# A change to a kernel

A Trainium2 kernel in Tile. Each change is traced through the code before it is run; then its result is given, and at the end why.

## The inputs

From the reference program:

~~~python
D_MODEL = 2048
BATCH = 1
SEQ = 256
DEPTH = 1
ATT_HEADS = 8
ATT_KV_HEADS = 2
HEAD_DIM = 128
IDX_HEADS = 8
IDX_DIM = 64
TOPK_MAX = 256
Q_BLOCK = 128
ROPE_THETA = 10000.0
ATT_SCALE = HEAD_DIM ** -0.5
IDX_SCALE = (IDX_HEADS * IDX_DIM) ** -0.5
HG_HEADS = 8
HG_KEY_DIM = 128
HG_VAL_DIM = 128
HG_CHUNK = 64
N_GROUPS = 4
EXPERTS_PER_GROUP = 8
N_EXPERTS = N_GROUPS * EXPERTS_PER_GROUP
EXPERT_FF = D_MODEL // 4
EPS = 1e-6
IN_SPLITS = (ATT_HEADS * HEAD_DIM, ATT_KV_HEADS * HEAD_DIM, ATT_KV_HEADS * HEAD_DIM,
             IDX_HEADS * IDX_DIM, IDX_DIM, IDX_HEADS,
             HG_HEADS * HG_KEY_DIM, HG_HEADS * HG_KEY_DIM, HG_HEADS * HG_VAL_DIM, HG_HEADS * HG_VAL_DIM,
             D_MODEL, D_MODEL)
IN_WIDTH = sum(IN_SPLITS)
kernel_name = 'hybrid_dsa_hgrn2_hmoe_block'
_first_inputs = setup_inputs
_narrow_inputs = setup_inputs
~~~

The reference program's inputs, by name, type and shape:

~~~text
x: float32 [1, 256, 2048]
c: float32 [1, 2048]
positions: int32 [1, 256]
w_ada: float32 [1, 2048, 12288]
b_ada: float32 [1, 12288]
g_norm1: float32 [1, 2048]
w_in: float32 [1, 2048, 10312]
g_head: float32 [1, 8, 128]
hg_lower_bounds: float32 [2, 1024]
w_attn_up: float32 [1, 1024, 2048]
w_hgrn_up: float32 [1, 1024, 2048]
w_out: float32 [1, 2048, 2048]
g_norm2: float32 [1, 2048]
w_router_group: float32 [1, 2048, 4]
b_router_group: float32 [1, 4]
w_router_expert: float32 [1, 2048, 32]
b_router_expert: float32 [1, 32]
w_exp_gate: float32 [1, 32, 2048, 512]
w_exp_up: float32 [1, 32, 2048, 512]
w_exp_down: float32 [1, 32, 512, 2048]
g_final: float32 [2048]
~~~

## The kernel

This version passes the check below. Parts that the changes do not touch are left out, as marked.

~~~python
from contextlib import ExitStack
import numpy as np
import concourse.bass as bass
from concourse import mybir
F32 = mybir.dt.float32
F32R = mybir.dt.float32r
I32 = mybir.dt.int32
AF = mybir.ActivationFunctionType
OP = mybir.AluOpType
AX = mybir.AxisListType
PSUM = bass.MemoryType.PSUM
D = 2048
S = 256
KT = D // 128
EPS = 1e-6
ATT_SCALE = 128 ** -0.5
IDX_SCALE = 512 ** -0.5
TOPK = 64
NEG = -1.0e30
LOWEST = -3.0e38
TAKEN = -3.3e38
C_HQ, C_HF, C_HI, C_HOG, C_GA, C_GH = 2120, 3144, 4168, 5192, 6216, 8264
N_EXP, CAP, FF = 32, 64, 512
FIRST_GROUPS = ((0, 2), (2, 2), (4, 4), (8, 4), (12, 4))
FIRST_DVE = (2, 3)
FIRST_HALVES = 1
FIRST_STEPS, PRODUCT_STEPS = 2, 1
ADA_SKIP = 6
ADA_MODES = "PPDDDDDDDDDDDDDD"
ADA_UNITS = []
for _b in range(0, 16, 2):
    _u = [(_b + i, q) for i in range(2) for q in range(4)]
    ADA_UNITS += _u if ADA_MODES[_b] == ADA_MODES[_b + 1] else sorted(_u, key=lambda x: x[1])
OUT_CHUNKS = tuple((512 * i, 512) for i in range(4))
GATE2_ROWS = ((), (), (0, 1), (2, 3))
FIRST_COLS = [(0, 512), (512, 512), (1024, 512), (1536, 292), (1828, 292), (2120, 512), (2632, 512),
              (C_HF, 512), (C_HI, 512), (C_HF + 512, 512), (C_HI + 512, 512)][:7 + 2 * FIRST_HALVES]
GATHERS = (2, 2) + (4,) * 7
DOWN_CHUNKS = OUT_CHUNKS
LAST_CHUNKS = DOWN_CHUNKS[:3] + ((1536, 256), (1792, 256))
R2, XG = 7, 22
def _two_pi():
    parts, rest = [], 2 * np.pi
    for _ in range(2):
        m, e = np.frexp(rest)
        p = float(np.ldexp(np.floor(m * 4096), e - 12))
        parts.append(p)
        rest -= p
    return parts + [float(np.float32(rest))]
TWO_PI = _two_pi()
K_ID, K_IOTA, K_KEEP = 0, 128, 192
K_U, K_V, K_SU, K_NC, K_INV, K_CH, K_N = 192, 320, 448, 576, 704, 800, 802
def constants():
    k = np.zeros((128, K_N), np.float32)
    i = np.arange(128)
    same = (i[:, None] // 64) == (i[None, :] // 64)
# ... lines 57 to 87 left out
PLACES = {}
# ... lines 89 to 92 left out
def packed(arrays):
    out = {n: np.empty(size, np.float32) for n, size in _end.items()}
    for (name, j, c, n), (_, off, shape) in PLACES.items():
        m = shape[1]
        w = arrays[name][0, 128 * j:128 * (j + m), c:c + n].reshape(m, 128, n)
        out[name][off:off + 128 * m * n] = w.transpose(1, 0, 2).reshape(-1)
    for name in ("w_exp_gate", "w_exp_up"):
        out[name] = np.ascontiguousarray(arrays[name][0].reshape(N_EXP, 4, 4, 128, FF).transpose(0, 1, 3, 2, 4))
    out["w_exp_down"] = np.ascontiguousarray(
        arrays["w_exp_down"][0].reshape(N_EXP, 4, 128, 4, 512).transpose(0, 3, 2, 1, 4))
    return out
class Block:
    def __init__(self, nc, tc, a):
        self.nc, self.tc, self.a = nc, tc, a
        with ExitStack() as ctx:
            self.ctx = ctx
            self.cst = ctx.enter_context(tc.tile_pool(name="cst", bufs=1))
            self.big = ctx.enter_context(tc.tile_pool(name="big", bufs=1))
            self.psum = ctx.enter_context(tc.tile_pool(name="ps", bufs=1, space=PSUM))
            self.n = 0
            self.sec = "a"
            with tc.tile_pool(name="dense", bufs=1, reuse_waits="tile") as self.dn:
# ... lines 115 to 120 left out
            with tc.tile_pool(name="moe", bufs=1, reuse_waits="tile") as self.moe:
                self.experts()
    def name(self, s):
        self.n += 1
        return f"{self.sec}_{s}{self.n}"
    def t8(self, shape, dt=F32):
        return self.big.tile(shape, dt, name=self.name("t8"), tag="t8", bufs=8)
    def t2(self, shape, dt=F32, tag="t2"):
        return self.dn.tile(shape, dt, name=self.name("t2"), tag=tag, bufs=25)
    def t1(self, shape, dt=F32):
        return self.dn.tile(shape, dt, name=self.name("t1"), tag="t1", bufs=6)
    def sm(self, shape, dt=F32):
        n = int(np.prod(shape[1:]))
        return self.dn.tile(shape, dt, name=self.name("sm"), tag="sm" if n <= 32 else "smm", bufs=40 if n <= 32 else 8)
    def keep(self, shape, dt=F32):
        return self.cst.tile(shape, dt, name=self.name("c"))
    def keepd(self, shape, dt=F32):
        return self.dn.tile(shape, dt, name=self.name("d"))
    def step(self, n=1):
        sec = self.sec
        for _ in range(n):
            while self.side:
                try:
                    next(self.side[0])
                    break
                except StopIteration:
                    self.side.pop(0)
        self.sec = sec
    def acc(self):
        return self.psum.tile([128, 512], F32, name=self.name("acc"), tag="acc", bufs=4)
    def misc(self):
        return self.psum.tile([128, 512], F32, name=self.name("ps"), tag="misc", bufs=3)
    def adabank(self):
        return self.psum.tile([128, 512], F32, name=self.name("ada"), tag="ada", bufs=1)
    def unit(self, key):
        array, off, shape = PLACES[key]
        t = self.big.tile(shape, F32, name=self.name("u"), tag="ring", bufs=4)
        n = int(np.prod(shape[1:]))
        self.nc.sync.dma_start(t.rearrange("p a b -> p (a b)"),
                               self.a[array][off:off + 128 * n].rearrange("(p n) -> p n", n=n))
        return t
    def rsqrt(self, v, n):
# ... lines 163 to 168 left out
        t, u = self.sm([128, 32]), self.sm([128, 32])
        for third in (True, False):
            nc.vector.tensor_mul(t[:, :n], y, v)
            nc.vector.tensor_mul(t[:, :n], t[:, :n], y)
            if third:
# ... lines 174 to 176 left out
                nc.vector.scalar_tensor_tensor(y, t[:, :n], 1.0, y, op0=OP.add, op1=OP.mult)
            else:
                nc.vector.tensor_scalar(t[:, :n], t[:, :n], -0.5, 1.5, op0=OP.mult, op1=OP.add)
                nc.vector.tensor_mul(y, y, t[:, :n])
        return y
    def mean_eps(self, ss, n):
        v = self.sm([128, 32])
        self.nc.vector.tensor_scalar(v[:, :ss.shape[-1]], ss, 1.0 / n, EPS, op0=OP.mult, op1=OP.add)
        return v[:, :ss.shape[-1]]
    def split_psum(self, ps, hi, lo, scale=1.0):
        nc = self.nc
        nc.scalar.activation(hi, ps, AF.Copy, scale=scale)
        if scale == 1.0:
            nc.vector.tensor_sub(lo, ps, hi.bitcast(F32))
        else:
            nc.vector.scalar_tensor_tensor(lo, ps, scale, hi.bitcast(F32), op0=OP.mult, op1=OP.subtract)
    def split_w(self, raw, n):
        nc = self.nc
        m = raw.shape[1]
        hi = self.dn.tile([128, m, n], F32R, name=self.name("wr"), tag="wr", bufs=3)
        lo = self.dn.tile([128, m, n], F32R, name=self.name("wl"), tag="wl", bufs=3)
        nc.scalar.activation(hi, raw, AF.Copy)
        nc.vector.tensor_sub(lo, raw, hi.bitcast(F32))
        return hi, lo
    def product(self, src, nk, c0, n, left, ps):
        nc = self.nc
        m = 1024 // n
        for u in range(nk // (2 * m)):
            raw = self.unit((src, 2 * m * u, c0, n))
            for q in range(2):
                hi, lo = self.split_w(raw[:, m * q:m * q + m, :], n)
                for jj in range(m):
                    j = m * (2 * u + q) + jj
# ... lines 210 to 214 left out
    def three(self, out, lr, ll, hi, lo, start, stop):
        mm = self.nc.tensor.matmul
        mm(out, lr, hi, start=start, stop=False)
        mm(out, lr, lo, start=False, stop=False)
        mm(out, ll, hi, start=False, stop=stop)
    def prepare(self):
# ... lines 221 to 225 left out
        crow = self.dn.tile([16, 128], F32, name="crow")
# ... lines 227 to 229 left out
        for t in range(2):
            x = self.t8([128, D])
            nc.sync.dma_start(x, a["x"][0, t * 128:(t + 1) * 128, :])
            self.xt.append(x)
        rows = self.dn.tile([128, 128], F32, name="rows")
# ... lines 235 to 238 left out
        grow = self.dn.tile([16, 128], F32, name="grow")
        q.dma_start(grow, a["g_final"].rearrange("(r f) -> r f", f=128))
        self.k, self.grow = k, grow
        self.ident = k[:, K_ID:K_ID + 128]
        self.U, self.V, self.SU, self.NC = [kd[:, i - K_KEEP:i - K_KEEP + 128] for i in (K_U, K_V, K_SU, K_NC)]
        self.inv = kd[:, K_INV - K_KEEP:K_INV - K_KEEP + 96]
# ... lines 245 to 251 left out
        ps = self.misc()
        nc.tensor.transpose(ps[:, :16], crow, self.ident[:16, :16])
        th = self.sm([128, 32])
        nc.scalar.activation(th[:, :16], ps[:, :16], AF.Tanh, scale=0.5)
        ca = self.keepd([128, 16])
        nc.vector.scalar_tensor_tensor(ca, th[:, :16], 1.0, ps[:, :16], op0=OP.add, op1=OP.mult)
# ... lines 258 to 267 left out
        ps = self.misc()
        nc.tensor.transpose(ps[:, :128], rows, self.ident)
        nc.vector.tensor_copy(cols, ps[:, :128])
        self.cols = cols
# ... lines 272 to 274 left out
    def first_norm(self):
        nc = self.nc
        self.yT = [self.t8([128, 8, 256]) for _ in range(2)]
        s1 = self.sm([128, 2])
        for t in range(2):
            ss = self.sm([128, 4])
            scr = self.misc()
            for c in range(4):
                nc.scalar.activation(scr, self.xt[t][:, c * 512:(c + 1) * 512], AF.Square, accum_out=ss[:, c:c + 1])
            nc.vector.tensor_reduce(s1[:, t:t + 1], ss, axis=AX.X, op=OP.add)
        r = self.rsqrt(self.mean_eps(s1, D), 2)
        for t in range(2):
            dg = self.t1([128, 128])
            nc.vector.tensor_scalar(dg, self.ident, r[:, t:t + 1], None, op0=OP.mult)
            for g in range(4):
# ... lines 290 to 314 left out
        ps = self.misc()
# ... lines 316 to 319 left out
        ps = self.misc()
# ... lines 321 to 323 left out
    def ada_columns(self, part, rhs):
        n, m = rhs.shape[-1], part.shape[-1] // 128
        ps = self.misc()
        for i in range(m):
            self.nc.tensor.matmul(ps[:, n * i:n * i + n], part[:, i * 128:(i + 1) * 128], rhs, start=True, stop=True)
        return ps[:, 0:m * n].rearrange("p (i r) -> p i r", r=n)
# ... lines 330 to 365 left out
    def gate_room(self, b):
        t = self.t2([128, 512])
        self.nc.gpsimd.memset(t, 0.0)
        c0 = (32 * 128, 80 * 128)[b // 12] + 512 * (b % 4)
        self.nc.gpsimd.dma_start(t[0:1, :], self.a["b_ada"][:, c0:c0 + 512])
        self.gates_in[b] = t
    def gate_rows(self, b, out):
        ps = self.misc()
        self.nc.tensor.matmul(ps, self.ones, self.gates_in[b], start=True, stop=True)
        self.nc.scalar.activation(out, ps, AF.Copy)
    def first_columns(self):
# ... lines 377 to 380 left out
        self.zi = [self.dn.tile([128, 584], F32, name=self.name("zi"), tag="zi", bufs=2) for _ in range(2)]
# ... lines 382 to 416 left out
        for g, (j0, nk) in enumerate(groups):
# ... lines 418 to 430 left out
            G = self.sm([128, nk, 2])
# ... lines 432 to 475 left out
    def forget(self, hh, z):
        nc = self.nc
        AB = []
# ... lines 479 to 484 left out
        A, B = AB
# ... lines 486 to 491 left out
    def left_h(self, j, t):
        s = slice(t * 128, (t + 1) * 128)
        return self.hr[j // 8][:, j % 8, s], self.hl[j // 8][:, j % 8, s]
# ... lines 495 to 534 left out
    def attention(self):
# ... lines 536 to 609 left out
        for t in range(2):
            nk = 128 * (t + 1)
            for g in range(2):
# ... lines 613 to 619 left out
                P = []
                for i2 in range(2):
# ... lines 622 to 628 left out
                    L = self.t2([128, 2, 256])
# ... lines 630 to 656 left out
    def dense_columns(self, c0):
        ps = [self.acc(), self.acc()]
        self.product("w_in", KT, c0, 512, self.left_h, ps)
        return ps
    def gate2(self, dst, ps, tmp):
        self.nc.scalar.activation(tmp, ps, AF.Tanh, scale=0.5)
        self.nc.vector.scalar_tensor_tensor(dst, tmp, 1.0, ps, op0=OP.add, op1=OP.mult)
    def middle_columns(self):
        self.sec = "hcol"
        nc, a = self.nc, self.a
        for hh in range(FIRST_HALVES, 2):
            self.forget(hh, self.dense_columns(C_HF + 512 * hh))
            ps = self.dense_columns(C_HI + 512 * hh)
            for t in range(2):
                v = self.t2([128, 512])
                nc.scalar.activation(v, ps[t], AF.Copy)
                self.v[t][hh] = v
        self.hog_columns()
# ... lines 675 to 677 left out
    def hog_columns(self):
        self.sec = "hog"
        nc, a = self.nc, self.a
        for hh in range(2):
            g = self.t2([128, 512])
            gh = a["g_head"].rearrange("o h v -> o (h v)")[:, hh * 512:(hh + 1) * 512]
            nc.gpsimd.dma_start(g, gh.to_broadcast([128, 512]))
            nc.vector.tensor_scalar(g, g, 0.5, None, op0=OP.mult)
            ps = self.dense_columns(C_HOG + 512 * hh)
# ... lines 687 to 691 left out
    def heads(self, x):
        return x.rearrange("p (h d) -> p h d", d=128)
    def hgrn(self):
# ... lines 695 to 699 left out
        for i in range(2):
            m = self.t2([128, 4, 128])
            nc.gpsimd.memset(m, 0.0)
            attm.append(m)
        self.yhT = [self.t8([128, 8, 256], F32R) for _ in range(2)]
        state = [None, None]
        late = []
        for hh in range(2):
            for t in range(2):
# ... lines 709 to 715 left out
                cum, rest, last = self.misc(), self.misc(), self.misc()
                mm(cum, self.U, lf, start=True, stop=True)
                mm(rest, self.V, lf, start=True, stop=True)
                for h in range(4):
                    mm(last[:, 2 * h:2 * h + 2], lf[:, h * 128:(h + 1) * 128], self.half, start=True, stop=True)
                qd, kd, ke = self.t2([128, 512]), self.t2([128, 512]), self.t2([128, 512])
                dec = self.sm([128, 4, 2])
                nc.scalar.activation(qd, cum, AF.Exp)
                nc.scalar.activation(kd, cum, AF.Exp, scale=-1.0)
                nc.scalar.activation(ke, rest, AF.Exp)
                nc.scalar.activation(dec, last[:, 0:8].rearrange("p (h c) -> p h c", c=2), AF.Exp)
# ... lines 727 to 731 left out
                T = []
                for src in (qd, kd):
                    ps = self.misc()
                    for h in range(4):
                        nc.tensor.transpose(ps[:, h * 128:(h + 1) * 128], src[:, h * 128:(h + 1) * 128], self.ident)
                    d = self.t2([128, 4, 128])
                    nc.scalar.activation(d, self.heads(ps), AF.Copy)
                    T.append(d)
                qdT, kdT = T
                ps = self.misc()
                for h in range(4):
                    mm(ps[:, h * 128:(h + 1) * 128], kdT[:, h, :], qdT[:, h, :], start=True, stop=True)
                am = attm[hh]
                nc.vector.copy_predicated(am, keepm[:, None, :].to_broadcast([128, 4, 128]), self.heads(ps))
                yield
                self.sec = "hgrn"
                o = self.misc()
                for h in range(4):
                    mm(o[:, h * 128:(h + 1) * 128], am[:, h, :], v[:, h * 128:(h + 1) * 128], start=h == 0,
                       stop=False, skip_group_check=True)
                for c in range(2):
                    rows = slice(64 * c, 64 * c + 64)
                    st = state[hh]
                    if st is not None:
                        for h in range(4):
                            mm(o[rows, h * 128:(h + 1) * 128], qdT[:, h, rows], st[:, h, :], start=False, stop=True,
                               skip_group_check=True)
                    if t == 1 and c == 1:
                        break
                    up = self.misc()
                    for h in range(4):
                        mm(up[:, h * 128:(h + 1) * 128], ke[rows, h * 128:(h + 1) * 128], v[rows, h * 128:(h + 1) * 128],
                           start=True, stop=True)
                    new = self.t2([128, 4, 128])
                    if st is None:
                        nc.vector.tensor_copy(new, self.heads(up))
                    else:
                        for h in range(4):
                            nc.vector.scalar_tensor_tensor(new[:, h, :], st[:, h, :], dec[:, h, c:c + 1],
# ... lines 771 to 774 left out
                on = self.t2([128, 4, 128])
                nc.scalar.activation(on, self.heads(o), AF.Copy)
                s2 = self.t1([128, 128])
                ss = self.sm([128, 4])
                for h in range(4):
                    nc.scalar.activation(s2, on[:, h, :], AF.Square, accum_out=ss[:, h:h + 1])
                r = self.rsqrt(self.mean_eps(ss, 128), 4)
                late.append((t, hh, on, r))
                yield
        for t, hh, on, r in late:
# ... lines 785 to 791 left out
            for h in range(4):
                nc.tensor.transpose(ps[:, h * 128:(h + 1) * 128], on[:, h, :], self.ident)
            s = slice(t * 128, (t + 1) * 128)
            self.split_psum(self.heads(ps), self.yhT[0][:, 4 * hh:4 * hh + 4, s], self.yhT[1][:, 4 * hh:4 * hh + 4, s])
            yield
    def spread(self, col, ps):
        nc = self.nc
        dg = self.t2([128, 512])
        for i in range(4):
            nc.vector.tensor_scalar(dg[:, i * 128:(i + 1) * 128], self.ident, col[:, i:i + 1], None, op0=OP.mult)
        nc.tensor.matmul(ps, self.ones, dg, start=True, stop=True)
    def gates(self):
        self.sec = "gate"
        self.sig = [[None] * 8 for _ in range(2)]
        for c in range(8):
            ps = self.dense_columns(C_GA + 512 * c)
            for t in range(2):
                g = self.t2([128, 512])
                self.nc.scalar.activation(g, ps[t], AF.Tanh, scale=0.5)
                self.sig[t][c] = g
    def left_of(self, pair):
        def left(j, t):
            s = slice(t * 128, (t + 1) * 128)
            return pair[0][:, j, s], pair[1][:, j, s]
        return left
    def left_m(self, j, t):
        s = slice(t * 128, (t + 1) * 128)
        return self.mT[j // 8][0][:, j % 8, s], self.mT[j // 8][1][:, j % 8, s]
    def merge(self):
        self.sec = "up"
        nc, a = self.nc, self.a
        self.sec = "up"
        self.mT = [[self.t8([128, 8, 256], F32R) for _ in range(2)] for _ in range(2)]
        for c in range(4):
            for k, (w, left) in enumerate((("w_attn_up", self.yaT), ("w_hgrn_up", self.yhT))):
# ... lines 827 to 831 left out
            for t in range(2):
# ... lines 833 to 835 left out
                for i in range(4):
                    nc.tensor.transpose(ps[:, i * 128:(i + 1) * 128], m[:, i * 128:(i + 1) * 128], self.ident)
                s = slice(t * 128, (t + 1) * 128)
                g, j = c // 2, 4 * (c % 2)
                self.split_psum(self.heads(ps), self.mT[g][0][:, j:j + 4, s], self.mT[g][1][:, j:j + 4, s], scale=0.5)
    def router_weights(self):
        nc, a = self.nc, self.a
        q = nc.sync
        wr = self.keepd([128, KT, 36])
        q.dma_start(wr[:, :, 0:4], a["w_router_group"][0].rearrange("(j p) e -> p j e", p=128))
        q.dma_start(wr[:, :, 4:36], a["w_router_expert"][0].rearrange("(j p) e -> p j e", p=128))
        br = self.keepd([128, 36])
        q.dma_start(br[:, 0:4], a["b_router_group"].to_broadcast([128, 4]))
        q.dma_start(br[:, 4:36], a["b_router_expert"].to_broadcast([128, 32]))
        self.wr, self.br = wr, br
        self.rev = self.keepd([128, 8])
        nc.vector.tensor_scalar(self.rev, self.k[:, K_IOTA:K_IOTA + 8], -1.0, 8.0, op0=OP.mult, op1=OP.add)
    def router_bias(self):
        nc = self.nc
        sh2, G2 = self.mod["sh2"], self.mod["sc2"]
        nc.vector.tensor_mul(G2, G2, self.cols[:, 112:128])
        tr = self.sm([128, 36])
        nc.vector.tensor_scalar(tr, self.wr[:, 0, :], sh2[:, 0:1], None, op0=OP.mult)
        for j in range(1, KT):
            nc.vector.scalar_tensor_tensor(tr, self.wr[:, j, :], sh2[:, j:j + 1], tr, op0=OP.mult, op1=OP.add)
        ps = self.misc()
        nc.tensor.matmul(ps[:, 0:36], self.ones, tr, start=True, stop=True)
        nc.vector.tensor_add(self.br, self.br, ps[:, 0:36])
        nc.vector.tensor_mul(self.wr, self.wr, G2[:, :, None].to_broadcast([128, KT, 36]))
    def project(self):
        self.sec = "out"
        nc, a = self.nc, self.a
        self.router_bias()
        self.x2 = [self.t8([128, D]) for _ in range(2)]
        self.gt2 = self.t8([128, D])
        chunks = OUT_CHUNKS
        ss = [self.sm([128, len(chunks)]) for _ in range(2)]
        rt = self.misc()
        for c, (c0, n) in enumerate(chunks):
            s = slice(c0, c0 + n)
            if c0 % 512 == 0:
                gt = self.t2([128, 512])
# ... lines 878 to 880 left out
            for i in GATE2_ROWS[c]:
                self.gate_rows(12 + i, self.gt2[:, 512 * i:512 * i + 512])
            x2 = []
            for t in range(2):
                x = self.t2([128, n])
                nc.gpsimd.dma_start(x, a["x"][0, t * 128:(t + 1) * 128, s])
                x2.append(self.x2[t][:, s])
                nc.vector.tensor_mul(x2[t], ps[t][:, :n], gt[:, c0 % 512:c0 % 512 + n])
                nc.vector.tensor_add(x2[t], x2[t], x)
                scr = self.t2([128, n])
                nc.scalar.activation(scr, x2[t], AF.Square, accum_out=ss[t][:, c:c + 1])
            for t in range(2):
                tp = self.misc()
                for i in range(n // 128):
                    nc.tensor.transpose(tp[:, i * 128:(i + 1) * 128], x2[t][:, i * 128:(i + 1) * 128], self.ident)
                xT = self.t2([128, n])
                if t:
                    nc.vector.tensor_copy(xT, tp[:, :n])
                else:
                    nc.scalar.activation(xT, tp[:, :n], AF.Copy)
                for i in range(n // 128):
                    nc.tensor.matmul(rt[:, 64 * t:64 * t + 36], xT[:, i * 128:(i + 1) * 128], self.wr[:, c0 // 128 + i, :],
                                     start=c == 0 and i == 0 and t == 0, stop=c == len(chunks) - 1 and i == n // 128 - 1,
                                     skip_group_check=True)
        rstd = self.keep([128, 2])
        v = self.sm([128, 2])
        for t in range(2):
            nc.vector.tensor_reduce(v[:, t:t + 1], ss[t], axis=AX.X, op=OP.add)
        r = self.rsqrt(self.mean_eps(v, D), 2)
        nc.vector.tensor_copy(rstd, r)
        self.rstd = rstd
        assert self.ada_i == 64
        self.route(rt)
    def route(self, rt):
        self.sec = "route"
        nc = self.nc
        V = nc.vector
        T = lambda n, m: self.sm([128, n, m])
        g, e = T(2, 4), T(8, 8)
        for t in range(2):
            for out, c0, n in ((e[:, 4 * t:4 * t + 4, :].rearrange("p g e -> p (g e)"), 4, 32), (g[:, t, :], 0, 4)):
                V.scalar_tensor_tensor(out, rt[:, 64 * t + c0:64 * t + c0 + n], self.rstd[:, t:t + 1], self.br[:, c0:c0 + n],
                                       op0=OP.mult, op1=OP.add)
        def first(v, r, n):
            mx, eq, m = T(r, 1), T(r, n), T(r, 1)
            V.tensor_reduce(mx, v, axis=AX.X, op=OP.max)
            V.tensor_tensor(eq, v, mx.to_broadcast([128, r, n]), op=OP.is_equal)
            V.tensor_mul(eq, eq, self.rev[:, None, 0:n].to_broadcast([128, r, n]))
            V.tensor_reduce(m, eq, axis=AX.X, op=OP.max)
            V.tensor_tensor(eq, eq, m.to_broadcast([128, r, n]), op=OP.is_equal)
            return mx, eq
        m1, o1 = first(e, 8, 8)
        gmax, og = first(g, 2, 4)
        e2 = T(8, 8)
        V.scalar_tensor_tensor(e2, o1, LOWEST, e, op0=OP.mult, op1=OP.add)
        eg = T(2, 4)
        V.tensor_sub(eg, g, gmax.to_broadcast([128, 2, 4]))
        nc.scalar.activation(eg, eg, AF.Exp)
        m2, o2 = first(e2, 8, 8)
        pg = T(2, 1)
        V.tensor_reduce(pg, eg, axis=AX.X, op=OP.add)
# ... lines 942 to 944 left out
        comb8 = self.comb.rearrange("p t (g e) -> p (t g) e", e=8)
        og1 = og.rearrange("p t g -> p (t g)")[:, :, None].to_broadcast([128, 8, 8])
        V.tensor_add(sel8, o1, o2)
        V.tensor_mul(sel8, sel8, og1)
# ... lines 949 to 952 left out
        V.tensor_scalar(den, ex, 1.0, None, op0=OP.add)
        d24 = den.rearrange("p (t g) o -> p t (g o)", t=2)
        V.tensor_mul(d24, d24, pg.to_broadcast([128, 2, 4]))
        V.reciprocal(den, den)
        V.tensor_mul(d24, d24, og)
        V.tensor_mul(comb8, o2, ex.to_broadcast([128, 8, 8]))
        V.tensor_add(comb8, comb8, o1)
        V.tensor_mul(comb8, comb8, den.to_broadcast([128, 8, 8]))
        pos = self.misc()
        su = self.SU
        nc.tensor.matmul(pos[:, 0:32], su, sel[:, 0, :], start=True, stop=True)
        nc.tensor.matmul(pos[:, 32:64], su, sel[:, 1, :], start=False, stop=False, skip_group_check=True)
        nc.tensor.matmul(pos[:, 32:64], self.ones, sel[:, 0, :], start=False, stop=True, skip_group_check=True)
        self.pos = self.keep([128, 2, 32])
        V.scalar_tensor_tensor(self.pos, pos[:, 0:64].rearrange("p (t e) -> p t e", t=2), 1.0, sel, op0=OP.add, op1=OP.mult)
        V.tensor_scalar(self.pos, self.pos, -1.0, None, op0=OP.add)
        self.over = self.keep([128, 2, 32])
        V.tensor_scalar(self.over, self.pos, float(CAP) - 0.5, None, op0=OP.is_gt)
        cnt = self.sm([128, 1])
        V.tensor_reduce(cnt, self.over.rearrange("p t e -> p (t e)"), axis=AX.X, op=OP.add)
        V.tensor_mul(self.over, self.over, self.comb)
        ps = self.misc()
        nc.tensor.matmul(ps[:, 0:1], self.ones, cnt, start=True, stop=True)
        self.flag = self.keep([128, 1], I32)
        V.tensor_copy(self.flag, ps[:, 0:1])
    def room(self, shape):
        tag, pool = self.ring_order[self.ring_i % len(self.ring_order)]
        self.ring_i += 1
        bufs = {"ring": 4, "t8": 8, "ring2": R2}[tag]
        return pool.tile(shape, F32, name=self.name("u"), tag=tag, bufs=bufs)
    def slot(self, src, shape):
        t = self.room(shape)
        if shape[2] == 512:
            self.nc.sync.dma_start(t.rearrange("p j f -> p (j f)"), src.rearrange("p j f -> p (j f)"))
        else:
            self.nc.sync.dma_start(t, src)
        return t
    def mt(self, shape, tag, bufs):
        return self.moe.tile(shape, F32, name=self.name(tag), tag=tag, bufs=bufs)
    def experts(self):
        self.sec = "moe"
        nc, a = self.nc, self.a
        V = nc.vector
        mm = nc.tensor.matmul
        self.ring_i = 0
        self.ring_order = [("ring", self.big)] * 4 + [("t8", self.big)] * 3 + [("ring2", self.moe)] * R2
        self.z = [self.t8([128, D]) for _ in range(2)]
        gt2 = self.gt2
        iota = self.k[:, K_IOTA:K_IOTA + CAP]
        wg, wu, wd = a["w_exp_gate"], a["w_exp_up"], a["w_exp_down"]
        waiting = None
        for g4, ge in enumerate(GATHERS):
            first = sum(GATHERS[:g4])
            P = []
            for t in range(2):
                p = self.mt([128, ge, CAP], "P", 4)
                for i in range(ge):
                    e = first + i
                    V.tensor_scalar(p[:, i, :], iota, self.pos[:, t, e:e + 1], self.rstd[:, t:t + 1], op0=OP.is_equal, op1=OP.mult)
                P.append(p.rearrange("p e s -> p (e s)"))
            xg = []
            if g4:
                self.gather(P, xg, KT)
            for pr in range(ge // 2):
                e0 = first + 2 * pr
                gT = []
                for i in range(2):
                    e = e0 + i
                    sl = slice((2 * pr + i) * CAP, (2 * pr + i + 1) * CAP)
                    gu = self.acc()
                    for u in range(4):
                        wgu = [self.slot(w[e, u], [128, 4, FF]) for w in (wg, wu)]
                        self.gather(P, xg, 4 * u + 4)
                        for jj in range(4):
                            j = 4 * u + jj
                            for k in range(2):
                                mm(gu[64 * k:64 * k + 64, :], xg[j][:, sl], wgu[k][:, jj, :], start=j == 0, stop=j == KT - 1,
                                   skip_group_check=True)
                    gs = self.mt([128, FF], "gu", 2)
                    V.tensor_copy(gs, gu)
                    ps = self.misc()
                    for f in range(4):
                        nc.tensor.transpose(ps[:, f * 128:(f + 1) * 128], gs[:, f * 128:(f + 1) * 128], self.ident)
                    v = ps.rearrange("p (f s) -> p f s", f=4)
                    si = self.mt([128, 4, CAP], "si", 2)
                    nc.scalar.activation(si, v[:, :, 0:CAP], AF.Silu)
                    h = self.mt([128, 4, CAP], "hT", 4)
                    V.tensor_mul(h, si, v[:, :, CAP:2 * CAP])
                    gT.append(h)
                ps = self.misc()
                for t in range(2):
                    p = self.mt([128, 2, CAP], "Pc", 4)
                    for i in range(2):
                        V.tensor_scalar(p[:, i, :], iota, self.pos[:, t, e0 + i:e0 + i + 1], self.comb[:, t, e0 + i:e0 + i + 1],
                                        op0=OP.is_equal, op1=OP.mult)
                    nc.tensor.transpose(ps[:, t * 128:(t + 1) * 128], p.rearrange("p e s -> p (e s)"), self.ident)
                sc = self.mt([128, 256], "S", 2)
                nc.scalar.activation(sc, ps[:, 0:256], AF.Copy)
                if e0 == N_EXP - 2:
                    self.prepare_finish()
                last = e0 == N_EXP - 2
                for c0, n in LAST_CHUNKS if last else DOWN_CHUNKS:
                    s = slice(c0, c0 + n)
                    wdd = [self.slot(wd[e0 + i, c0 // 512, :, :, c0 % 512:c0 % 512 + n], [128, 4, n]) for i in range(2)]
                    yp = self.acc()
                    for f in range(4):
                        for i in range(2):
                            mm(yp[64 * i:64 * i + 64, :n], gT[i][:, f, :], wdd[i][:, f, :], start=f == 0, stop=f == 3,
                               skip_group_check=True)
                    ys = self.mt([128, n], "ys", 4)
                    V.tensor_mul(ys, yp[:, :n], gt2[:, s])
                    if waiting:
                        self.scatter(*waiting)
                    waiting = (sc, ys, c0, n, e0)
                if last:
                    self.scatter(*waiting)
        self.overflow(wg, wu, wd, gt2)
        self.finish()
    def overflow(self, wg, wu, wd, gt2):
        nc, tc = self.nc, self.tc
        V = nc.vector
        mm = nc.tensor.matmul
        n = nc.values_load(self.flag[0:1, 0:1], min_val=0, max_val=2 * S)
        with tc.If(n > 0):
            P = []
            for t in range(2):
                p = self.mt([128, 2, 128], "P", 4)
                V.memset(p, 0.0)
                V.tensor_scalar(p[:, t, :], self.ident, self.rstd[:, t:t + 1], None, op0=OP.mult)
                P.append(p.rearrange("p e s -> p (e s)"))
            self.ring_i, self.ring_order = 0, [("ring", self.big)] * 2
            room = [self.room([128, 8, 256]) for _ in range(2)]
            self.ring_i, self.ring_order = 0, [("ring2", self.moe)] * R2
            xg = self.gather(P, [], KT, [room[j // 8][:, j % 8, :] for j in range(KT)])
            with tc.For_i(0, N_EXP, 1) as e:
                pg = [self.acc(), self.acc()]
                pu = [self.acc(), self.acc()]
                one = bass.ds(e, 1)
                for u in range(4):
                    wgu = [self.slot(w[one, u].rearrange("o p j f -> p (o j) f"), [128, 4, FF]) for w in (wg, wu)]
                    for jj in range(4):
                        j = 4 * u + jj
                        for t in range(2):
                            for k, ps in ((0, pg), (1, pu)):
                                mm(ps[t], xg[j][:, t * 128:(t + 1) * 128], wgu[k][:, jj, :], start=j == 0, stop=j == KT - 1)
                hT = []
                for t in range(2):
                    h = self.mt([128, FF], "ys", 4)
                    nc.scalar.activation(h, pg[t], AF.Silu)
                    V.tensor_mul(h, h, pu[t])
                    ps = self.misc()
                    for f in range(4):
                        nc.tensor.transpose(ps[:, f * 128:(f + 1) * 128], h[:, f * 128:(f + 1) * 128], self.ident)
                    x = self.mt([128, FF], "gu", 2)
                    V.tensor_copy(x, ps)
                    hT.append(x)
                for c in range(4):
                    s = slice(512 * c, 512 * c + 512)
                    w = self.slot(wd[one, c].rearrange("o p j d -> p (o j) d"), [128, 4, 512])
                    for t in range(2):
                        ps = self.misc()
                        for f in range(4):
                            mm(ps, hT[t][:, f * 128:(f + 1) * 128], w[:, f, :], start=f == 0, stop=f == 3)
                        y = self.mt([128, 512], "ys", 4)
                        V.tensor_mul(y, ps, gt2[:, s])
                        z = self.z[t][:, s]
                        V.scalar_tensor_tensor(z, y, self.over[:, t, one], z, op0=OP.mult, op1=OP.add)
            for c0, n in LAST_CHUNKS:
                self.scale_columns(c0, n)
    def gather(self, P, xg, upto, room=None):
        nc = self.nc
        n = P[0].shape[-1]
        while len(xg) < upto:
            j = len(xg)
            ps = self.misc()
            for t in range(2):
                nc.tensor.matmul(ps[:, 0:n], self.x2[t][:, j * 128:(j + 1) * 128], P[t], start=t == 0, stop=t == 1)
            x = room[j] if room else self.mt([128, n], "xg", XG)
            nc.scalar.activation(x, ps[:, 0:n], AF.Identity, scale=self.mod["sc2"][:, j:j + 1], bias=self.mod["sh2"][:, j:j + 1])
            xg.append(x)
        return xg
    def scatter(self, sc, ys, c0, n, e0):
        s = slice(c0, c0 + n)
        for t in range(2):
            ps = self.misc()
            self.nc.tensor.matmul(ps[:, :n], sc[:, t * 128:(t + 1) * 128], ys, start=True, stop=True)
            self.nc.vector.tensor_add(self.z[t][:, s], (self.z if e0 else self.x2)[t][:, s], ps[:, :n])
        if e0 == N_EXP - 2:
            self.scale_columns(c0, n)
    def rows_of(self, col):
        dg = self.mt([128, 512], "ys", 4)
        for i in range(4):
            self.nc.vector.tensor_scalar(dg[:, i * 128:(i + 1) * 128], self.ident, col[:, i:i + 1], None, op0=OP.mult)
        ps = self.acc()
        self.nc.tensor.matmul(ps, self.ones, dg, start=True, stop=True)
        return ps
    def prepare_finish(self):
        nc = self.nc
        self.zg = [self.t8([128, D]) for _ in range(2)]
        self.ring_i, self.ring_order = 0, [("ring", self.big)] * 4 + [("ring2", self.moe)] * R2
        self.ss = [self.mt([128, len(LAST_CHUNKS)], "ss", 2) for _ in range(2)]
        self.gf = []
        for c in range(4):
            ps = self.rows_of(self.gfin[:, 4 * c:4 * c + 4])
            for i in range(2):
                x = self.mt([128, 256], "xg", XG)
                nc.scalar.activation(x, ps[:, 256 * i:256 * i + 256], AF.Copy)
                self.gf.append(x)
    def scale_columns(self, c0, n):
        nc = self.nc
        c = [c for c, _ in LAST_CHUNKS].index(c0)
        for t in range(2):
            scr = self.mt([128, n], "ys", 4)
            nc.scalar.activation(scr, self.z[t][:, c0:c0 + n], AF.Square, accum_out=self.ss[t][:, c:c + 1])
        for t in range(2):
            for b in range(c0, c0 + n, 256):
                nc.vector.tensor_mul(self.zg[t][:, b:b + 256], self.z[t][:, b:b + 256], self.gf[b // 256])
    def finish(self):
        self.sec = "fin"
        nc, a = self.nc, self.a
        V = nc.vector
        v = self.mt([128, 2], "s2", 2)
        for t in range(2):
            V.tensor_reduce(v[:, t:t + 1], self.ss[t], axis=AX.X, op=OP.add)
        self.sm = lambda shape, dt=F32: self.moe.tile(shape, dt, name=self.name("sm"), tag="sm", bufs=8)
        r = self.rsqrt(self.mean_eps(v, D), 2)
        for c in range(4):
            s = slice(512 * c, 512 * c + 512)
            nc.scalar.activation(self.zg[0][:, s], self.zg[0][:, s], AF.Copy, scale=r[:, 0:1])
            V.tensor_scalar(self.zg[1][:, s], self.zg[1][:, s], r[:, 1:2], None, op0=OP.mult)
            for t in range(2):
                nc.sync.dma_start(a["out"][0, t * 128:(t + 1) * 128, s], self.zg[t][:, s])
def body(nc, tc, a):
    Block(nc, tc, a)
_INS = ["x", "c", "positions", "w_ada", "b_ada", "g_norm1", "w_in", "g_head", "hg_lower_bounds", "w_attn_up", "w_hgrn_up",
        "w_out", "g_norm2", "w_router_group", "b_router_group", "w_router_expert", "b_router_expert",
        "w_exp_gate", "w_exp_up", "w_exp_down", "g_final"]
def kernel(**inputs):
    import concourse.bacc as bacc
    import concourse.tile as tile
    from concourse.bass_utils import run_bass_kernel_spmd
    nc = bacc.Bacc("TRN2", target_bir_lowering=False, num_devices=1)
# ... lines 1195 to 1197 left out
    a = {n: nc.dram_tensor(n, v.shape, mybir.dt.from_np(v.dtype), kind="ExternalInput").ap() for n, v in arrays.items()}
    a["out"] = nc.dram_tensor("out", (1, S, D), F32, kind="ExternalOutput").ap()
    with tile.TileContext(nc) as tc:
        body(nc, tc, a)
    r = run_bass_kernel_spmd(nc, [arrays], core_ids=[0])
    return r.results[0]["out"]
~~~

## The check

Each version is built for the chip and then run in the instruction-level simulator with its race detector on. The run must end, and the outputs must be finite and agree with the reference within bounds. A version can fail by a data race, a semaphore race, a deadlock, NaN or inf, wrong values, a read of memory that it has not written, or a refusal by the build. The simulator fills memory that was never written with NaN and refuses most reads of bytes that still belong to an earlier tile. Tile gives a tile its slot at its first write; tiles of one tag take their slots in the order in which the code first writes them, while other ready work may be reordered; a deadlock over slots is found when the kernel is built. The race detector takes semaphore waits and drains, with what follows from them, as order. Queue order serves between TensorE's matmuls and transposes, except in the row-tile case below; on another engine it does not order a compute instruction's write after an earlier compute instruction's read, whatever the distance. It also counts as data races, when nothing orders them, two engines on one PSUM bank and 32-partition quadrant, reads included; two matmuls from different row tiles of one tiling mode into one bank and quadrant; and two Pool instructions in which different Q7 cores both read or both write the same 16 partitions, the cores being counted from each operand's start partition. A wait on an engine's compute instruction covers its earlier compute instructions. Most reads of SBUF or PSUM bytes last written under another tensor's name are refused, padding included.

## Change 1, to the kernel above

~~~diff
--- before.py
+++ after.py
@@ -38,7 +38,7 @@
 GATHERS = (2, 2) + (4,) * 7
 DOWN_CHUNKS = OUT_CHUNKS
 LAST_CHUNKS = DOWN_CHUNKS[:3] + ((1536, 256), (1792, 256))
-R2, XG = 7, 22
+R2, XG = 7, 18
 def _two_pi():
     parts, rest = [], 2 * np.pi
     for _ in range(2):
@@ -910,6 +910,11 @@
         nc.vector.tensor_copy(rstd, r)
         self.rstd = rstd
         assert self.ada_i == 64
+        self.xs = [[self.t8([128, D], F32R) for _ in range(2)] for _ in range(2)]
+        for c in range(4):
+            for t in range(2):
+                s = slice(512 * c, 512 * c + 512)
+                nc.scalar.activation(self.xs[t][0][:, s], self.x2[t][:, s], AF.Copy, scale=rstd[:, t:t + 1])
         self.route(rt)
     def route(self, rt):
         self.sec = "route"
@@ -975,6 +980,11 @@
         nc.tensor.matmul(ps[:, 0:1], self.ones, cnt, start=True, stop=True)
         self.flag = self.keep([128, 1], I32)
         V.tensor_copy(self.flag, ps[:, 0:1])
+        for c in range(4):
+            for t in range(2):
+                s = slice(512 * c, 512 * c + 512)
+                V.scalar_tensor_tensor(self.xs[t][1][:, s], self.x2[t][:, s], self.rstd[:, t:t + 1],
+                                       self.xs[t][0][:, s].bitcast(F32), op0=OP.mult, op1=OP.subtract)
     def room(self, shape):
         tag, pool = self.ring_order[self.ring_i % len(self.ring_order)]
         self.ring_i += 1
@@ -987,16 +997,16 @@
         else:
             self.nc.sync.dma_start(t, src)
         return t
-    def mt(self, shape, tag, bufs):
-        return self.moe.tile(shape, F32, name=self.name(tag), tag=tag, bufs=bufs)
+    def mt(self, shape, tag, bufs, dt=F32):
+        return self.moe.tile(shape, dt, name=self.name(tag), tag=tag, bufs=bufs)
     def experts(self):
         self.sec = "moe"
         nc, a = self.nc, self.a
         V = nc.vector
         mm = nc.tensor.matmul
         self.ring_i = 0
-        self.ring_order = [("ring", self.big)] * 4 + [("t8", self.big)] * 3 + [("ring2", self.moe)] * R2
-        self.z = [self.t8([128, D]) for _ in range(2)]
+        self.ring_order = [("ring", self.big)] * 4 + [("t8", self.big)] * 1 + [("ring2", self.moe)] * R2
+        self.z = self.x2
         gt2 = self.gt2
         iota = self.k[:, K_IOTA:K_IOTA + CAP]
         wg, wu, wd = a["w_exp_gate"], a["w_exp_up"], a["w_exp_down"]
@@ -1005,10 +1015,10 @@
             first = sum(GATHERS[:g4])
             P = []
             for t in range(2):
-                p = self.mt([128, ge, CAP], "P", 4)
+                p = self.mt([128, ge, CAP], "P", 4, F32R)
                 for i in range(ge):
                     e = first + i
-                    V.tensor_scalar(p[:, i, :], iota, self.pos[:, t, e:e + 1], self.rstd[:, t:t + 1], op0=OP.is_equal, op1=OP.mult)
+                    V.tensor_scalar(p[:, i, :], iota, self.pos[:, t, e:e + 1], None, op0=OP.is_equal)
                 P.append(p.rearrange("p e s -> p (e s)"))
             xg = []
             if g4:
@@ -1046,8 +1056,11 @@
                         V.tensor_scalar(p[:, i, :], iota, self.pos[:, t, e0 + i:e0 + i + 1], self.comb[:, t, e0 + i:e0 + i + 1],
                                         op0=OP.is_equal, op1=OP.mult)
                     nc.tensor.transpose(ps[:, t * 128:(t + 1) * 128], p.rearrange("p e s -> p (e s)"), self.ident)
-                sc = self.mt([128, 256], "S", 2)
-                nc.scalar.activation(sc, ps[:, 0:256], AF.Copy)
+                sc = self.mt([128, 256], "S", 2, F32R)
+                V.tensor_scalar(sc, ps[:, 0:256], 0.0, None, op0=OP.is_gt)
+                scr = self.mt([128, 256], "Sw", 2)
+                cw = self.mt([128, 1], "cw", 2)
+                nc.scalar.activation(scr, ps[:, 0:256], AF.Copy, accum_out=cw)
                 if e0 == N_EXP - 2:
                     self.prepare_finish()
                 last = e0 == N_EXP - 2
@@ -1059,8 +1072,11 @@
                         for i in range(2):
                             mm(yp[64 * i:64 * i + 64, :n], gT[i][:, f, :], wdd[i][:, f, :], start=f == 0, stop=f == 3,
                                skip_group_check=True)
-                    ys = self.mt([128, n], "ys", 4)
-                    V.tensor_mul(ys, yp[:, :n], gt2[:, s])
+                    raw = self.mt([128, n], "ys", 2)
+                    V.scalar_tensor_tensor(raw, yp[:, :n], cw, gt2[:, s], op0=OP.mult, op1=OP.mult)
+                    ys = [self.mt([128, n], "yp", 4, F32R) for _ in range(2)]
+                    nc.scalar.activation(ys[0], raw, AF.Copy)
+                    V.tensor_sub(ys[1], raw, ys[0].bitcast(F32))
                     if waiting:
                         self.scatter(*waiting)
                     waiting = (sc, ys, c0, n, e0)
@@ -1076,9 +1092,9 @@
         with tc.If(n > 0):
             P = []
             for t in range(2):
-                p = self.mt([128, 2, 128], "P", 4)
-                V.memset(p, 0.0)
-                V.tensor_scalar(p[:, t, :], self.ident, self.rstd[:, t:t + 1], None, op0=OP.mult)
+                p = self.mt([128, 2, 128], "P", 4, F32R)
+                V.tensor_scalar(p, self.ident[:, None, :].to_broadcast([128, 2, 128]), 0.0, None, op0=OP.mult)
+                V.tensor_copy(p[:, t, :], self.ident)
                 P.append(p.rearrange("p e s -> p (e s)"))
             self.ring_i, self.ring_order = 0, [("ring", self.big)] * 2
             room = [self.room([128, 8, 256]) for _ in range(2)]
@@ -1097,7 +1113,7 @@
                                 mm(ps[t], xg[j][:, t * 128:(t + 1) * 128], wgu[k][:, jj, :], start=j == 0, stop=j == KT - 1)
                 hT = []
                 for t in range(2):
-                    h = self.mt([128, FF], "ys", 4)
+                    h = self.mt([128, FF], "ys", 2)
                     nc.scalar.activation(h, pg[t], AF.Silu)
                     V.tensor_mul(h, h, pu[t])
                     ps = self.misc()
@@ -1113,7 +1129,7 @@
                         ps = self.misc()
                         for f in range(4):
                             mm(ps, hT[t][:, f * 128:(f + 1) * 128], w[:, f, :], start=f == 0, stop=f == 3)
-                        y = self.mt([128, 512], "ys", 4)
+                        y = self.mt([128, 512], "ys", 2)
                         V.tensor_mul(y, ps, gt2[:, s])
                         z = self.z[t][:, s]
                         V.scalar_tensor_tensor(z, y, self.over[:, t, one], z, op0=OP.mult, op1=OP.add)
@@ -1126,7 +1142,9 @@
             j = len(xg)
             ps = self.misc()
             for t in range(2):
-                nc.tensor.matmul(ps[:, 0:n], self.x2[t][:, j * 128:(j + 1) * 128], P[t], start=t == 0, stop=t == 1)
+                for i in range(2):
+                    nc.tensor.matmul(ps[:, 0:n], self.xs[t][i][:, j * 128:(j + 1) * 128], P[t], start=t == 0 and i == 0,
+                                     stop=t == 1 and i == 1)
             x = room[j] if room else self.mt([128, n], "xg", XG)
             nc.scalar.activation(x, ps[:, 0:n], AF.Identity, scale=self.mod["sc2"][:, j:j + 1], bias=self.mod["sh2"][:, j:j + 1])
             xg.append(x)
@@ -1135,12 +1153,13 @@
         s = slice(c0, c0 + n)
         for t in range(2):
             ps = self.misc()
-            self.nc.tensor.matmul(ps[:, :n], sc[:, t * 128:(t + 1) * 128], ys, start=True, stop=True)
-            self.nc.vector.tensor_add(self.z[t][:, s], (self.z if e0 else self.x2)[t][:, s], ps[:, :n])
+            for i in range(2):
+                self.nc.tensor.matmul(ps[:, :n], sc[:, t * 128:(t + 1) * 128], ys[i], start=i == 0, stop=i == 1)
+            self.nc.vector.tensor_add(self.z[t][:, s], self.z[t][:, s], ps[:, :n])
         if e0 == N_EXP - 2:
             self.scale_columns(c0, n)
     def rows_of(self, col):
-        dg = self.mt([128, 512], "ys", 4)
+        dg = self.mt([128, 512], "ys", 2)
         for i in range(4):
             self.nc.vector.tensor_scalar(dg[:, i * 128:(i + 1) * 128], self.ident, col[:, i:i + 1], None, op0=OP.mult)
         ps = self.acc()
@@ -1162,7 +1181,7 @@
         nc = self.nc
         c = [c for c, _ in LAST_CHUNKS].index(c0)
         for t in range(2):
-            scr = self.mt([128, n], "ys", 4)
+            scr = self.mt([128, n], "ys", 2)
             nc.scalar.activation(scr, self.z[t][:, c0:c0 + n], AF.Square, accum_out=self.ss[t][:, c:c + 1])
         for t in range(2):
             for b in range(c0, c0 + n, 256):
~~~

### Trace

1. The hunks, in order.
   - `XG` goes from 22 to 18, the buffer count of tag "xg".
   - `project` allocates four F32R "t8" tiles, `self.xs[t][0..1]`, and ScalarE writes `xs[t][0] = x2 * rstd`.
   - `route` writes `xs[t][1]`, the remainder, on VectorE.
   - `mt` gains a dtype argument.
   - `ring_order` drops from three "t8" entries to one, and `self.z` becomes `self.x2`.
   - `P` becomes an F32R 0/1 mask without rstd.
   - `sc` becomes an F32R 0/1 mask. New tags "Sw" (2) and "cw" (2) appear, `cw` being an accumulator output.
   - `ys` becomes `raw` (tag "ys", 2 buffers) plus two F32R tiles in tag "yp" (4).
   - `overflow` builds `P` in F32R, and its "ys" tiles use 2 buffers.
   - `gather` uses four matmuls over `xs`; `scatter` uses two matmuls and updates z in place.
   - `rows_of` and `scale_columns` use "ys" with 2 buffers.

2. New values in `project`. `xs[t][0]` reads `x2` and `rstd`, both written above it; ScalarE reads SBUF and takes a [128,1] scale, the form that `finish` also uses. `xs[t][1]` reads `x2`, `self.rstd` and `xs[t][0]`; `x2` and `xs[t][0]` are written whole by the four chunk trips of 512. The subtraction forms the remainder of the same product. Is the memory free at that point? The "t8" tag holds 8 slots of 8 KiB. During the output product the printed lines need mT (4), x2 (2) and gt2 (1). After the product mT is finished, so the four xs tiles can take its slots. That gives x2 2 + gt2 1 + xs 4 = 7 held, and one spare.

3. Gather arithmetic. The matmul sums `xs_hi^T P + xs_lo^T P` over two token tiles, with start only at t=0, i=0 and stop at t=1, i=1. Both operands are F32R. P is 1 where pos equals the slot, so the result is x2*rstd for the chosen token, as before. This one group opens and closes in one bank. In `overflow`, P is zeroed by multiplying the finite identity by 0.0 and then gets the identity in block t; every element is written first. The values hold.

4. Scatter arithmetic. `ps[:, 0:256]` has slots of two experts on partitions and 256 tokens in the free dimension. Each slot holds at most one token, so the accumulated row sum is that token's comb weight, and `is_gt` 0.0 gives the mask where the weight is positive. An empty slot gives weight 0. `raw = yp * cw * gt2` has one PSUM tensor input and one SBUF tensor, with `cw` as pointer scalar, which is legal. VectorE and ScalarE both read the bank of `ps`, but Tile serializes same-bank access within a tensor. Updating z in place from x2 gives x2 + sum, and gather no longer reads x2, so the loss of the original is harmless.

5. Small tags. "yp": chunk 0 takes two tiles kept in `waiting`, chunk 1 takes two more, then scatter of chunk 0 frees two; the third chunk finds two. Four suffice. "ys": raw is dead after the two splits; `scr` and `dg` are short-lived. "S" with 2: the waiting sc of the last pair plus the new one. "xg" with 18: a group holds 16. The next group's gather follows the previous experts' reads in program order, and the eight `gf` tiles come after the last expert's gate matmuls. No cycle there.

6. Space. In the moe pool, xg loses 4 KiB, ys loses 4 KiB, yp adds 8 KiB, Sw adds 2 KiB, cw is tiny: about +2 KiB. The pool `cst` depends on omitted lines, so the total cannot be formed.

7. The "t8" tag in `experts`. Before the change: z 2, gt2 1, x2 2, ring 3, total 8. At the last pair `prepare_finish` took `self.zg` (2 tiles) and reset the ring without "t8", so two of the three ring slots served zg.
   After the change: x2 which is z 2, gt2 1, xs 4, ring 1, total 8. `self.zg = [self.t8([128, D]) for _ in range(2)]` still asks for two slots. Can one of the seven others be released before zg is first written?

8. The first write of zg is in `scale_columns`: `nc.vector.tensor_mul(self.zg[t][:, b:b + 256], ...)`, called from `scatter` when `e0 == N_EXP - 2`, that is e0 = 30. The first such call is for c0 = 0, made while chunk 512 is processed. With t=0, zg[0] takes the slot of the last ring "t8" tile once its matmuls end. With t=1, zg[1] needs another slot.
   - xs: `overflow` calls `self.gather(P, [], KT, ...)`, which reads `self.xs[t][i]` for both t and both i. All four are live through overflow.
   - gt2: `V.tensor_mul(y, ps, gt2[:, s])` in overflow, so live.
   - z (x2): read and written in overflow and its `scale_columns`, so live.
   All seven have accessors inside `tc.If(n > 0)`. A release waits on all accessors, whether or not the branch is taken at run time.

9. Could the If block be scheduled ahead of zg[1]'s first write? The block writes z, which the earlier `scale_columns` reads (`self.z[t][:, c0:c0 + n]`), and it rewrites zg through its own `scale_columns`; both must follow the earlier accesses. The block is one scheduling unit, so its gather cannot go ahead alone. Thus zg[1] waits for a release that waits for the If block, and the If block waits for zg[1]'s write. That is a closed cycle.

10. Could tag sharing give a ninth slot? `t8` passes `bufs=8`, and every tile here is at most 8 KiB. The moe tiles use other tags. There is none.

11. Weighing: values, engines and the small tags hold in the printed lines; the space total stays open. The slot shortage at zg[1] does not depend on schedule: seven tiles stay live through overflow, and zg needs two of the eight slots. The forecast is a slot deadlock found when the kernel is built.

Verdict before the run: it deadlocks (chance of passing: 4 in 100).

### Result

The version deadlocked.

~~~text
DeadlockException: Deadlock detected!
Tile moe_t82665_11529 (needed by I-11636, InstTensorTensor from kernel.py::1188) is waiting for a slot of tag 't8' of pool 'big' (bufs=8); all of that tag's slots are held by moe_t82664_11528, out_t81184_5782, out_t81185_5783, out_t81186_5784, out_t81340_6590, out_t81341_6591, out_t81342_6592, out_t81343_6593.
If the tiles on a line above must be live at the same time, raise bufs= for their tag or give some of them another tag.
  line 1219, in kernel: with tile.TileContext(nc) as tc:
~~~

## Trying a fix

Steps 8 and 9 found this fault: tile t82665 is `self.zg[1]`, refused at its first write on line 1188, `zg[0]` being t82664. The other seven names fit `x2`, `gt2` and the four `xs` tiles, which fill the 8 slots of 't8'. A repair can supply a slot outside that tag; "ring2" has equally large ones.

~~~diff
--- before.py
+++ after.py
@@ -1168,5 +1168,5 @@
     def prepare_finish(self):
         nc = self.nc
-        self.zg = [self.t8([128, D]) for _ in range(2)]
+        self.zg = [self.t8([128, D]), self.mt([128, D], "ring2", R2)]
         self.ring_i, self.ring_order = 0, [("ring", self.big)] * 4 + [("ring2", self.moe)] * R2
         self.ss = [self.mt([128, len(LAST_CHUNKS)], "ss", 2) for _ in range(2)]
~~~

`zg[0]` keeps the slot of the last "t8" ring tile. `zg[1]` takes one of seven "ring2" slots, freed by weight matmuls that need nothing from zg. Six stay for the down chunks and for the loop in `overflow`, which needs two weight tiles at once. No bytes are added, since both tags hold 8 KiB tiles. What remains is a fault hidden so far: the pool total, or an F32R value or accuracy bound not exercised before. Chance of passing: 83 in 100.

The patched version deadlocked.

~~~text
DeadlockException: Deadlock detected!
Tile moe_u2760_11890 (needed by I-11874, BassTileLoopBlock from kernel.py::1103) is waiting for a slot of tag 'ring2' of pool 'moe' (bufs=7); only 1 of that tag's slots is held (by moe_ring22665_11529), but this control-flow block can't start until as many are free as its body uses.
If the tiles on a line above must be live at the same time, raise bufs= for their tag or give some of them another tag.
  line 1219, in kernel: with tile.TileContext(nc) as tc:
~~~

### A second try, on top of the first

The first try's cause was right: 't8' no longer deadlocks. Its patch fell short. The new message names `moe_ring22665_11529`, which is `zg[1]`, as the only held slot of 'ring2', 7 buffers. The loop at line 1103, the `For_i` of `overflow`, cannot start until as many slots are free as its body uses. One trip calls `self.slot` 4 * 2 + 4 = 12 times, all on `ring2`, so it asks for all 7, and `zg[1]` lives until `finish`, past the loop. The forecast's two live weight tiles was the wrong count. A repair can supply a slot of a tag from which the loop draws no new tile. Tag "ring" has 4 of 8 KiB; `overflow` takes only 2 of them, for `room`, outside the loop, which leaves one for `zg[1]`.

~~~diff
--- before.py
+++ after.py
@@ -1168,5 +1168,5 @@
     def prepare_finish(self):
         nc = self.nc
-        self.zg = [self.t8([128, D]), self.mt([128, D], "ring2", R2)]
+        self.zg = [self.t8([128, D]), self.big.tile([128, D], F32, name=self.name("zg"), tag="ring", bufs=4)]
         self.ring_i, self.ring_order = 0, [("ring", self.big)] * 4 + [("ring2", self.moe)] * R2
         self.ss = [self.mt([128, len(LAST_CHUNKS)], "ss", 2) for _ in range(2)]
~~~

`zg[1]` holds one of four "ring" slots; three remain, two for `room` in `overflow`, and all seven of "ring2" are free for the loop. The slot is freed by earlier weight matmuls, none of which waits for zg, so no new cycle arises. The size fits the tag and adds no bytes. The "ys" and "gu" tiles of the loop are released before it. A fault in the values could still appear, as no run has reached them. Chance of passing: 84 in 100.

The patched version passed the check.

The pass confirms that both shortages are gone, and values and space are within bounds; the patched version was not run on a chip. The patch cures the fault for the check and keeps the whole change. It gives up one of four "ring" slots from the first write of `zg[1]` on. The last pair draws its four "ring" weight tiles for the first two chunks, before that write in program order. After it the printed lines take only the two `room` tiles from that tag. `bufs=9` in `t8` would need 8 KiB more, in a pool whose total rests on left-out lines.

## Why change 1 failed

A tile's slot comes free only after every accessor of the tile, whether or not the branch of a conditional block is taken. That follows from how Tile orders releases. Before the change, two of the three "t8" slots that the weight ring used went to `zg`, and that protected these lines.

The first try showed a second rule. A control-flow block cannot start until a tag's free slots, with those that tiles of its body already hold, make up as many as its body uses (at most all of the tag's slots), whatever number of tiles is live at one moment. The expert loop of `overflow` draws 12 tiles from the seven slots of "ring2", so a tile that lives across the loop may hold none of them. The loop draws no new tile from tag "ring", and the two `room` tiles beside `zg[1]` leave one of its four slots to spare.

On a chip. The build stops while the instructions are being ordered, so no program exists and nothing reaches a chip.

The trace in hindsight. Steps 7 to 9 decided it: the count of 2 + 1 + 4 + 1 = 8, the first write of `zg[1]` in `scale_columns`, and the accessors inside `overflow`. Step 2 rests partly on left-out lines, since `merge` and `project` are only partly printed. The space sum that step 6 left open is settled by the patched version, which keeps the moe tags and buffer counts of the change. That version also bears out steps 3 and 4 on values within the check's bounds, except that nothing printed shows whether an input took the branch in `overflow`, so its values stay open. The trace did not count the slots that the loop in `overflow` asks for before it starts; only the first try brought that out.

To carry over. When a change gives long-lived tiles to a shared tag, recount that tag's slots at every later first write, including tiles allocated near the end, and count as held every tile that must still be read or written after that write, a later conditional block included. Before moving such a tile to another tag, count also the slots that the body of each later control-flow block uses, since the block starts only when that many (at most all of the tag's slots) are free or already held by tiles of its body.
